# A change to a kernel

A Trainium2 kernel in raw Bass. Each change is traced through the code before it is run; then its result is given, and at the end why.

## The inputs

From the reference program:

~~~python
D_MODEL = 1024
BATCH = 1
SEQ = 512
DEPTH = 1
HEAD_DIM = 64
ATTN_SCALE = HEAD_DIM ** -0.5
QBLK = 128
A_HEADS = 8
A_LATENT = 128
IDX_HEADS = 8
IDX_DIM = 64
IDX_SCALE = (IDX_HEADS * IDX_DIM) ** -0.5
TOPK_MAX = 256
B_HEADS = 4
C_GROUPS = ((128, 1), (512, 4), (2048, 16))
C_HEADS_PER_GROUP = 4
C_HEADS = C_HEADS_PER_GROUP * len(C_GROUPS)
N_BUCKETS = 32
MAX_DISTANCE = 2048
N_BIAS_HEADS = A_HEADS + B_HEADS + C_HEADS
D_FF = -(-8 * D_MODEL // (3 * 256)) * 256
N_BRANCH = 3
IN_SPLITS = (A_HEADS * HEAD_DIM, A_LATENT, IDX_HEADS * IDX_DIM, IDX_DIM, IDX_HEADS,
             B_HEADS * 2 * HEAD_DIM, B_HEADS * 2 * HEAD_DIM, B_HEADS * 2 * HEAD_DIM,
             C_HEADS * HEAD_DIM, C_HEADS * HEAD_DIM, C_HEADS * HEAD_DIM,
             D_MODEL, D_MODEL, D_MODEL)
IN_WIDTH = sum(IN_SPLITS)
EPS = 1e-6
kernel_name = 'hybrid_dsa_diff_dilated_gated_block'
_drawn_inputs = setup_inputs
def setup_inputs(seed: int = 0) -> dict:
    key = jax.random.key(seed)
    ks = jax.random.split(key, 24)
    f32 = jnp.float32
    nrm = lambda k, shape, s: jax.random.normal(k, shape, f32) * s
    gain = lambda k, shape: 1.0 + 0.02 * jax.random.normal(k, shape, f32)
    L, D = DEPTH, D_MODEL
    return {
        'x': nrm(ks[0], (BATCH, SEQ, D), 1.0),
        'c': nrm(ks[1], (BATCH, D), 1.0),
        'w_ada': nrm(ks[2], (L, D, 6 * D), D ** -0.5),
        'b_ada': nrm(ks[3], (L, 6 * D), 0.02),
        'g_norm1': gain(ks[4], (L, D)),
        'w_in': nrm(ks[5], (L, D, IN_WIDTH), D ** -0.5),
        'w_uk': nrm(ks[6], (L, A_HEADS, HEAD_DIM, A_LATENT), HEAD_DIM ** -0.5),
        'w_uv': nrm(ks[7], (L, A_HEADS, A_LATENT, HEAD_DIM), A_LATENT ** -0.5),
        'g_kv': gain(ks[8], (L, A_LATENT)),
        'lam_q1': nrm(ks[9], (L, HEAD_DIM), 0.1),
        'lam_k1': nrm(ks[10], (L, HEAD_DIM), 0.1),
        'lam_q2': nrm(ks[11], (L, HEAD_DIM), 0.1),
        'lam_k2': nrm(ks[12], (L, HEAD_DIM), 0.1),
        'g_subln': gain(ks[13], (L, 2 * HEAD_DIM)),
        'w_branch_a': nrm(ks[14], (L, A_HEADS * HEAD_DIM, D), (A_HEADS * HEAD_DIM) ** -0.5),
        'w_branch_b': nrm(ks[15], (L, B_HEADS * 2 * HEAD_DIM, D), (B_HEADS * 2 * HEAD_DIM) ** -0.5),
        'w_branch_c': nrm(ks[16], (L, C_HEADS_PER_GROUP * HEAD_DIM, D), (C_HEADS_PER_GROUP * HEAD_DIM) ** -0.5),
        'w_out': nrm(ks[17], (L, D, D), D ** -0.5),
        'g_norm2': gain(ks[18], (L, D)),
        'w_gate_up': nrm(ks[19], (L, D, 2 * D_FF), D ** -0.5),
        'w_down': nrm(ks[20], (L, D_FF, D), D_FF ** -0.5),
        'rel_bias': nrm(ks[21], (N_BUCKETS, N_BIAS_HEADS), 0.5),
        'g_final': gain(ks[22], (D,)),
    }
def setup_inputs(seed=0):
    import zlib
    import numpy as np
    out = dict(_drawn_inputs(seed))
    spreads = {}
    factors = {'g_norm1': 4.097,
     'g_kv': 8.0,
     'lam_q1': 22.987,
     'lam_k1': 34.566,
     'lam_k2': 40.128,
     'g_subln': 28.778,
     'g_norm2': 4.641,
     'g_final': 8.138,
     'lam_q2': 8.0}
    for name, (base, spread) in spreads.items():
        noise = np.random.default_rng([zlib.crc32(name.encode()), seed]).standard_normal(out[name].shape)
        drawn = base * np.exp(spread * noise) if base else spread * noise
        out[name] = __import__('jax').numpy.asarray(drawn.astype(out[name].dtype))
    for name, factor in factors.items():
        out[name] = (out[name] * factor).astype(out[name].dtype)
    return out
~~~

## The kernel

This version passes the check below. Parts that the changes do not touch are left out, as marked.

~~~python
from contextlib import ExitStack
import concourse.bass as bass
from concourse import mybir
F32 = mybir.dt.float32
F32R = mybir.dt.float32r
ALU = mybir.AluOpType
ACT = mybir.ActivationFunctionType
P = 128
D = 1024
S = 512
KT = D // P
NBLK = S // P
DH = 64
# ... lines 14 to 16 left out
CW = 256
TOPK = 128
EPS = 1e-6
ATTN_SCALE = DH ** -0.5
# ... lines 21 to 48 left out
    return range(max(transposed_upto(v - 1) + 1, 0), transposed_upto(v) + 1)
def products_at(v):
    return range(max(multiplied_upto(v - 1) + 1, 0), multiplied_upto(v) + 1)
def subs_of(v):
    return [v] if v < MIX_B else [MIX_B + 2 * (v - MIX_B), MIX_B + 2 * (v - MIX_B) + 1]
def mix_of(k):
    return k if k < MIX_B else MIX_B + (k - MIX_B) // 2
def blk_of(v):
    return v // 4 if v < MIX_A else v % 4
def width_of(v):
    if v < MIX_C1:
        return P if v < 4 else 2 * P
# ... lines 61 to 66 stand in the diff
    return (p - 36) // 4 if 36 <= p <= 64 and p % 4 == 0 else None
def ob_at(v):
    return (v - 73) // 4 if 73 <= v <= 85 and (v - 73) % 4 == 0 else None
def dense_at(v):
    if v < MIX_A:
        return ("bqk", v // 4), range(2 * (v % 4), 2 * (v % 4) + 2)
    n, part = divmod(v - MIX_A - 2, 4)
    if 0 <= n < 8 and part < 3:
        return ("bv", n), (range(0, 3), range(3, 6), range(6, 8))[part]
    for n, v0 in enumerate(Z_STEPS):
        if v0 <= v < v0 + 3:
            return ("z", n), (range(0, 3), range(3, 6), range(6, 8))[v - v0]
# ... lines 79 to 85 left out
def attention_tiles():
# ... lines 87 to 90 left out
        if dense_at(v) is not None and 0 in dense_at(v)[1]:
# ... lines 92 to 99 left out
    return {n: TL_ATT + t for t, n in enumerate(names)}
# ... lines 101 to 113 left out
def hybrid_block(nc, a, out):
# ... lines 115 to 119 left out
    with ctx:
        h_hi = place("h_hi", 0, [P, KT, S], F32R)
        h_lo = place("h_lo", 16, [P, KT, S], F32R)
        w_raw = [place(f"w_raw{s}", 32 + 8 * s, [P, KT, CW]) for s in range(2)]
        w_hi = [place(f"w_hi{s}", 48 + 8 * s, [P, KT, CW], F32R) for s in range(2)]
        w_lo = [place(f"w_lo{s}", 64 + 8 * s, [P, KT, CW], F32R) for s in range(2)]
        ident = place("ident", 80, [P, P])
        ones = place("ones", 80.5, [P, P])
        gkv = place("gkv", 81, [P, P])
# ... lines 129 to 131 left out
        junk = [place(f"junk{b}", R + 49 + 4 * b, [P, D]) for b in range(2)]
# ... lines 133 to 142 left out
        aq_T = place("aq_T", R + 0, [P, 4, S])
        kv_T = place("kv_T", R + 8, [P, S])
        kv_nat = place("kv_nat", R + 10, [P, NBLK, P])
# ... lines 146 to 149 left out
        iw_T = place("iw_T", R + 27, [P, S])
        relu_t = [place(f"relu_t{b}", R + at, [P, S]) for b, at in enumerate((21, 23, 29, 31))]
        akv_T = place("akv_T", R + 121.25, [P, S])
        seen = place("seen", R + 101, [P, S])
        cqk = place("cqk", R + 33, [P, 12, S])
        cv = place("cv", R + 57, [P, NBLK, 3 * CW])
# ... lines 156 to 215 left out
        ms_x, rs_x, ms_kv, rs_kv, ms_n, rs_n = (col(4) for _ in range(6))
        ms_b, rs_b, half = col(16), col(16), col(16)
        i_w = col(32)
# ... lines 219 to 224 left out
        tile_ps = [bank("tile_ps0"), bank("tile_ps1")]
        s_ps = [bank("s_ps0"), bank("s_ps1")]
        t_ps = [bank("t_ps0"), bank("t_ps1")]
        o_ps = [bank("o_ps0"), bank("o_ps1")]
# ... lines 229 to 235 left out
        tile_made = [sem("tile_made0"), sem("tile_made1")]
# ... lines 237 to 256 left out
        rows_stored = sem("rows_stored")
# ... lines 258 to 262 left out
        kv_sq = sem("kv_sq")
# ... lines 264 to 267 left out
        pow_in = sem("pow_in")
        pow_out = sem("pow_out")
# ... lines 270 to 275 left out
        akv_t = sem("akv_t")
        kv_norm = sem("kv_norm")
        kvt_made = sem("kvt_made")
        kv_ready = sem("kv_ready")
# ... lines 280 to 284 left out
        idx_relu = sem("idx_relu")
        idx_added = sem("idx_added")
# ... lines 287 to 339 left out
        def wait_tile_made(eng, t, i=0, per=0):
            b, k = use(t, i, per)
            eng.wait_ge(tile_made[b], k + 1)
# ... lines 343 to 346 left out
        def wait_tile_out(eng, t):
            b, k = use(t)
            eng.wait_ge(tile_out[b], k + 1)
# ... lines 350 to 368 left out
        def _(sp):
# ... lines 370 to 406 left out
            sp.wait_ge(akv_t, 1)
# ... lines 408 to 501 left out
        def _(pool):
            pool.memset(ident[:], 0.0).then_inc(pool_seq, 1)
# ... lines 504 to 507 left out
            pool.affine_select(out=ident[:], in_=ident[:], compare_op=ALU.not_equal, fill=1.0, base=0,
# ... lines 509 to 511 left out
            for j, n in enumerate(("lam_q1", "lam_k1", "lam_q2", "lam_k2")):
                pool.dma_start(lamv[:, j, :], a[n].to_broadcast([P, DH])).then_inc(small_in, 16)
            pool.dma_start(gkv[:], a["g_kv"].to_broadcast([P, P])).then_inc(small_in, 16)
# ... lines 515 to 517 left out
            def power(n, dst, src, w):
                pool.wait_ge(pow_in, n)
                pool.tensor_tensor(dst, src, half[:, 0:w], ALU.pow).then_inc(pow_out, 1)
# ... lines 521 to 523 left out
            for r0, n, c0, w, f0 in ((0, 12, ROW_AB, W_AB, FL_AB), (12, 4, ROW_C0, W_C0, FL_C0),
                                     (16, 4, ROW_C1, W_C1, FL_C1), (20, 4, ROW_C2, W_C1, FL_C2)):
                pool.dma_start(row_dram[0, f0:f0 + n * w].rearrange("(n w) -> n w", w=w), brow[r0:r0 + n, c0:c0 + w]) \
                    .then_inc(rows_stored, 16)
            pool.wait_ge(rows_stored, 16 * 4)
            pool.dma_start(rep_dram, row_dram.to_broadcast([P, FL_W])).then_inc(rows_copied, 16)
            power(2, rs_kv, ms_kv, 4)
            def mask_table(v):
# ... lines 532 to 539 left out
                pool.tensor_tensor(tm[v % 2][:, 0:w], table_of(v), score[:, off:off + w], ALU.add) \
                    .then_inc(masked, 1)
            for v in range(MIX_A - 1, MIX_B + 16 + 1):
                if MIX_A <= v + 1 < MIX_B:
                    mask_table(v + 1)
                if MIX_A <= v - 1 < MIX_B:
                    pool.wait_ge(recip_made, v - MIX_A)
                    b = nl_of(v - 1)[0][:, 0:width_of(v - 1)]
                    pool.tensor_scalar(b, b, recip[:, v - 1:v], 1.0, ALU.mult, ALU.mult).then_inc(normed, 1)
                if MIX_B <= v - 1 < N_MIX:
# ... lines 550 to 552 left out
                    pool.tensor_scalar(b, b, recip[:, k:k + 1], neg_lam, ALU.mult, ALU.mult).then_inc(normed, 1)
# ... lines 554 to 557 left out
            def add_squares(m, total, src, made):
                pool.wait_ge(made, m + 1)
                n = 2 + 2 * (total + m)
                if m:
                    pool.tensor_tensor(sq_t[:], src, src, ALU.mult).then_inc(pool_seq, 1)
                    pool.wait_ge(pool_seq, n + 1)
                    pool.tensor_tensor(sq_acc[:], sq_acc[:], sq_t[:], ALU.add).then_inc(pool_seq, 1)
                else:
                    pool.tensor_tensor(sq_acc[:], src, src, ALU.mult).then_inc(pool_seq, 2)
# ... lines 567 to 571 left out
            for kt in range(KT):
# ... lines 573 to 575 left out
                pool.tensor_scalar(n_u[kt % 2][:], n_t[:, kt, :], amp2[:, kt:kt + 1], shift2[:, kt:kt + 1],
                                   ALU.mult, ALU.add).then_inc(n_u_made, 1)
# ... lines 578 to 582 left out
        def _(pe):
            def chunk_ready(n, i=0, per=0):
                s, k = use(n, i, per)
                pe.wait_ge(w_split[s], k + 1)
                return s
            def tile_start(t, i=0, per=0):
                b, k = use(t, i, per)
                if t >= 2:
                    pe.wait_ge(tile_out[b], k)
                return b
            def project(s, t, x_hi, x_lo, kts, m0, mw=P, i=0, per=0, first=True, last=True, ready=None):
                b = tile_start(t, i, per) if first else use(t, i, per)[0]
                for n, (kw, kx) in enumerate(kts):
                    wh, wl = w_hi[s][:, kw, m0:m0 + mw], w_lo[s][:, kw, m0:m0 + mw]
                    start, stop = first and n == 0, last and n == len(kts) - 1
                    if ready is not None:
                        pe.wait_ge(ready, n + 1)
                    pe.matmul(tile_ps[b][0:mw, :], wh, x_hi[:, kx, :], start=start, stop=False)
                    pe.matmul(tile_ps[b][0:mw, :], wh, x_lo[:, kx, :], start=False, stop=False)
                    mm = pe.matmul(tile_ps[b][0:mw, :], wl, x_hi[:, kx, :], start=False, stop=stop)
                if last:
# ... lines 604 to 619 stand in the diff
                    project(s, t + m, *x, kts, m * P, mw[m], i, tper, ready=None if m else ready)
            def mod_columns(sums, n, m0, i=0):
                for m in range(n):
                    mm = pe.matmul(mod_ps[:, bass.ds(m0 + m + 8 * i, 1)], sums[:, m * P:(m + 1) * P], ones[:, 0:1],
                                   start=True, stop=True)
                mm.then_inc(mod_made, 1)
            pe.wait_ge(vec_in, 16 * 6)
            pe.wait_ge(consts, 4)
            pe.transpose(s_ps[0][:, 0:81], prow[0:81, :], ident[0:81, 0:81]).then_inc(pe0, 1)
            pe.wait_ge(oh_in, 32)
            for j in range(3):
                pe.matmul([t_ps[0], t_ps[1], s_ps[1]][j][0:24, :], relb[:, :], onehot[:, j * S:(j + 1) * S],
                          start=True, stop=True).then_inc(pe0, 1)
            pe.wait_ge(x_scaled, NBLK)
            pe.wait_ge(brow_out, 3)
            for kt in range(KT):
                if kt >= 4:
                    pe.wait_ge(xt_read, kt - 3)
                for r in range(NBLK):
                    mm = pe.transpose(xt_bank(kt)[:, r * P:(r + 1) * P], x_nat[:, r, kt * P:(kt + 1) * P], ident[:])
                mm.then_inc(xt_made, 1)
            for g in range(2):
                pe.wait_ge(ada1_added, KT * (g + 1))
                mod_columns(ada1_sum[g], 8, 8 * g)
# ... lines 644 to 670 stand in the diff
                pe.matmul(ps[:, 0:P * (i + 1)], iq_split[:, h, i * P:(i + 1) * P],
# ... lines 672 to 677 stand in the diff
            def turn_values(m):
                wait_tile_out(pe, TL_CV + m)
                if m >= 2:
                    pe.wait_ge(cv_copied, m - 1)
                for r in range(NBLK):
                    mm = pe.transpose(t_ps[m % 2][:, r * P:(r + 1) * P], pt[m % 2][:, r * P:(r + 1) * P], ident[:])
                mm.then_inc(cv_turned, 1)
            s = chunk_ready(12)
            for m in range(2):
                project(s, TL_CV + m, h_hi, h_lo, straight, m * P)
            s = chunk_ready(13)
            project(s, TL_CV + 2, h_hi, h_lo, straight, 0)
            turn_values(0)
            turn_values(1)
            project(s, TL_CV + 3, h_hi, h_lo, straight, P)
# ... lines 693 to 695 left out
            def scores(k):
# ... lines 697 to 710 left out
                elif v < MIX_B:
# ... lines 712 to 714 left out
                    mm = pe.matmul(ps[:, 0:w], qlat[h % 2][:, i * P:(i + 1) * P], kv_T[:, 0:w], start=True, stop=True)
# ... lines 716 to 720 left out
            def transpose_probs(v):
# ... lines 722 to 730 left out
                for j in range(width_of(v) // P):
                    mm = pe.transpose(t_ps[v % 2][:, j * P:(j + 1) * P], src[:, j * P:(j + 1) * P], ident[:])
                mm.then_inc(transposed, 1)
            def times_values(v):
# ... lines 735 to 746 left out
                o, p_t, nj = o_ps[g % 2], pt[v % 2], width_of(v) // P
                for j in range(nj):
                    p_j, flags = p_t[:, j * P:(j + 1) * P], dict(start=j == 0, stop=j == nj - 1)
                    if v < MIX_C1:
                        h, i = v % 4, v // 4
                        mm = pe.matmul(o[:, h * DH:(h + 1) * DH], p_j, cv[:, i + 1 - nj + j, h * DH:(h + 1) * DH],
                                       **flags)
                    elif v < MIX_A:
                        h, r = v % 4, (v - MIX_C1) // 4
                        c0 = CW * (1 + j) + h * DH
                        mm = pe.matmul(o[:, h * DH:(h + 1) * DH], p_j, cv[:, r, c0:c0 + DH], **flags)
                    elif v < MIX_B:
                        i = v % 4
                        mm = pe.matmul(o[:, i * P:(i + 1) * P], kv_nat[:, j, :], p_j, **flags)
# ... lines 761 to 767 left out
            def latent_queries(h):
                b = tile_start(ATT_TILE["qlat", h])
# ... lines 770 to 772 left out
                pe.matmul(tile_ps[b][:], w_uk[d0:d0 + DH, h // 2, :], aq_T[d0:d0 + DH, h // 2, :],
                          start=True, stop=True).then_inc(tile_made[b], 1)
            def up_values(h):
                b = tile_start(ATT_TILE["uv", h])
                pe.wait_ge(olat_in, h + 1)
                pe.matmul(tile_ps[b][0:DH, :], w_uv[:, h, :], olat[:], start=True, stop=True) \
                    .then_inc(tile_made[b], 1)
            def transpose_c(t):
                b = tile_start(ATT_TILE["oc", t])
# ... lines 782 to 784 left out
                mm.then_inc(tile_made[b], 1)
            def transpose_b(h):
# ... lines 787 to 790 left out
                mm.then_inc(tile_made[b], 1)
            def project_z(v):
# ... lines 793 to 795 left out
                project((CH_Z + n // 2) % 2, ATT_TILE["z", n], h_hi, h_lo, [(k, k) for k in kts], n % 2 * P,
                        first=0 in kts, last=KT - 1 in kts)
            def project_b(v):
# ... lines 799 to 802 left out
                if kind == "bqk":
                    project((CH_BQK + n // 2) % 2, t, h_hi, h_lo, [(k, k) for k in kts], n % 2 * P,
                            first=0 in kts, last=KT - 1 in kts)
# ... lines 806 to 808 left out
                for kt in kts:
                    hh, hl = h_hi[:, kt, r * P:(r + 1) * P], h_lo[:, kt, r * P:(r + 1) * P]
# ... lines 811 to 813 left out
                if KT - 1 in kts:
                    mm.then_inc(tile_made[b], 1)
            pe.wait_ge(idx_relu, 24)
            pe.wait_ge(kv_ready, 1)
# ... lines 818 to 866 left out
            for m in range(KT):
                if m % 2 == 0:
                    s = chunk_ready(CH_OUT + m // 2)
                project(s, TL_OUT + m, mg_hi, mg_lo, straight, (m % 2) * P, ready=mg_split if m == 0 else None)
# ... lines 871 to 874 left out
                for r in range(NBLK):
                    mm = pe.transpose(s_ps[m % 2][:, r * P:(r + 1) * P], x_res[:, r, m * P:(m + 1) * P], ident[:])
                mm.then_inc(xr_made, 1)
            def sum_squares(n):
                pe.wait_ge(squared, n)
                for r in range(NBLK):
                    pe.matmul(t_ps[0][:, 8 * r:8 * r + 1], sq_acc[:, r * P:(r + 1) * P], ones[:, 0:1],
                              start=r == 0, stop=False)
                pe.wait_ge(last_sq, n)
                for r in range(NBLK):
                    mm = pe.matmul(t_ps[0][:, 8 * r:8 * r + 1], sq_last[:, r * P:(r + 1) * P], ones[:, 0:1],
# ... lines 886 to 891 left out
            for r in range(NBLK):
                mm = pe.matmul(t_ps[1][:, r * P:(r + 1) * P], ones[:], diag[:, r, :], start=True, stop=True)
            mm.then_inc(rstd_made, 1)
            with pe.Fori(0, 11) as i:
                project_two(CH_GU + 0, TL_GU + 0, i, 2, 4, ready=h2_ready)
                project_two(CH_GU + 1, TL_GU + 2, i, 2, 4)
            pe.wait_ge(f_split, FT)
            for m in range(4):
                for c in range(3):
                    s = chunk_ready(CH_DN + 3 * m + c)
                    kts = [(k, c * KT + k) for k in range(min(KT, FT - c * KT))]
                    for half_ in range(2):
                        mm, _ = project(s, TL_DN + 2 * m + half_, f_hi, f_lo, kts, half_ * P,
                                        first=c == 0, last=c == 2)
                    if c < 2:
                        mm.then_inc(dn_used, 1)
            def untranspose(half_):
                for b in range(NBLK):
                    if half_ == 1 and b == NBLK - 1:
                        pe.wait_ge(o_done[0], 1)
                    for j in range(4):
                        mm = pe.transpose(out_bank(b, half_)[:, j * P:(j + 1) * P],
                                          x2g[:, 4 * half_ + j, b * P:(b + 1) * P], ident[:])
# ... lines 915 to 921 left out
        def _(act):
            def make_hi(n, t_before, i=0, per=0, tper=0, used=None, kt=KT):
                s, k = use(n, i, per)
                act.wait_ge(w_loaded[s], (k + 1) * 16 + (16 if s == 0 and n >= 2 else 0))
                if used is not None:
                    act.wait_ge(dn_used, used)
                elif t_before is not None:
                    wait_tile_made(act, t_before, i, tper)
                nc.scalar.activation(w_hi[s][:, 0:kt, :], w_raw[s][:, 0:kt, :], ACT.Copy).then_inc(w_hi_made[s], 1)
            def evacuate(t, dst, scale=1.0, i=0, per=0, width=S, parts=P):
                wait_tile_made(act, t, i, per)
                b = t % 2
                nc.scalar.activation(dst, tile_ps[b][0:parts, 0:width], ACT.Copy, scale=scale) \
                    .then_inc(tile_out[b], 1)
            act.wait_ge(cols_ready, 1)
            act.activation(c_exp, c_col, ACT.Exp, scale=-1.0).then_inc(c_exp_made, 1)
            for b in range(NBLK):
# ... lines 939 to 942 left out
                act.activation(junk[b % 2][:], x_nat[:, b, :], ACT.Square, scale=D ** -0.5,
                               accum_out=ms_x[:, b:b + 1]).then_inc(x_sq, 1)
            act.wait_ge(pow_out, 1)
            for b in range(NBLK):
                act.activation(x_nat[:, b, :], x_nat[:, b, :], ACT.Copy, scale=rs_x[:, b:b + 1]).then_inc(x_scaled, 1)
            for j, ps in enumerate((t_ps[0], t_ps[1], s_ps[1])):
# ... lines 949 to 953 left out
            make_hi(0, None)
            for kt in range(KT):
                act.wait_ge(h_full_made, kt + 1)
                act.activation(h_hi[:, kt, :], x_T[:, kt, :], ACT.Copy).then_inc(h_hi_made, 1)
            make_hi(1, None)
            act.wait_ge(lam_dot, 1)
            act.activation(lam_e, lam_s, ACT.Exp).then_inc(lam_exped, 1)
            def query_hi(t):
                wait_tile_made(act, t)
                act.activation(iq_split[0:DH, 2 * t, :], tile_ps[t % 2][0:DH, :], ACT.Copy)
                act.activation(iq_split[DH:P, 2 * t + 1, :], tile_ps[t % 2][DH:P, :], ACT.Copy).then_inc(iq_hi_made, 1)
            for t in (0, 1):
                query_hi(t)
            make_hi(2, 1)
            for t in (2, 3):
                query_hi(t)
            make_hi(3, 3)
            evacuate(4, akv_T[:])
            wait_tile_made(act, 5)
            act.activation(ik_hi[0:DH, :], tile_ps[1][0:DH, :], ACT.Copy)
# ... lines 974 to 1000 stand in the diff
                                     tile_ps[t % 2][:].rearrange("p (t r) -> p r t", r=4), ACT.Copy, scale=scale) \
                    .then_inc(tile_out[t % 2], 1)
            for i in range(3):
                for j, scale in enumerate((-ATTN_SCALE, 1.0)):
                    make_hi(CH_CQK + 2 * i + j + 1, TL_CQK + 4 * i + 2 * j - 1)
                    for m in range(2):
                        t, dst = TL_CQK + 4 * i + 2 * j + m, cqk[:, 2 * i + 6 * j + m, :]
                        if i == 0:
                            evacuate(t, dst, scale)
                        else:
                            evacuate_residues(t, dst, scale)
            def copy_turned(m):
                act.wait_ge(cv_turned, m + 1)
                act.activation(cv[:, :, CW + m * P:CW + (m + 1) * P],
                               t_ps[m % 2][:].rearrange("p (r c) -> p r c", r=4), ACT.Copy).then_inc(cv_copied, 1)
            make_hi(13, TL_CV - 1)
# ... lines 1017 to 1019 left out
            make_hi(14, TL_CV + 1)
# ... lines 1021 to 1026 left out
            def exponentials(k):
                act.wait_ge(shifted, k + 1)
                b = nl_of(k)[0][:, 0:width_of(mix_of(k))]
                act.activation(b, b, ACT.Exp, bias=negmax[:, k:k + 1], scale=-1.0,
                               accum_out=expsum[:, k:k + 1]).then_inc(exped, 1)
            def copy_transposed(v):
# ... lines 1033 to 1040 left out
                act.activation(pt[v % 2][:, 0:w], t_ps[v % 2][:, 0:w], ACT.Copy).then_inc(pt_ready, 1)
            def split_hi(name, dst, parts=P, scale=1.0):
                t = ATT_TILE[name]
                wait_tile_made(act, t)
                act.activation(dst, tile_ps[t % 2][0:parts, :], ACT.Copy, scale=scale).then_inc(att_hi, 1)
            for v in range(N_STEP):
                if v and dense_ending_at(v - 1) is not None:
                    kind, n = dense_ending_at(v - 1)
                    if kind == "z":
                        evacuate(ATT_TILE["z", n], z0[:, n, :])
                    elif kind == "bqk":
                        evacuate(ATT_TILE["bqk", n], bqk[:, n // 2 // 2 * 2 + n // 2 % 2 * 4 + n % 2, :],
                                 1.0 if n // 2 % 2 else -ATTN_SCALE)
                    else:
                        evacuate(ATT_TILE["bv", n], bv[:, n % 4, n // 4 * CW:(n // 4 + 1) * CW], width=CW)
# ... lines 1056 to 1065 left out
                if v and chunk_starting_at(v - 1) is not None:
# ... lines 1067 to 1069 left out
                    make_hi(n + 1, before[n] if n in before else ATT_TILE[dense_at(v - 2)[0]],
                            kt=4 if n + 1 == chunk_z(0) + 3 else KT)
                if qlat_at(v) is not None:
                    h = qlat_at(v)
                    evacuate(ATT_TILE["qlat", h], qlat[h % 2][:])
# ... lines 1075 to 1079 left out
                for p in products_at(v):
                    if MIX_A <= p < MIX_B and p % 4 == 3:
# ... lines 1082 to 1085 left out
                        act.activation(olat[:], o_ps[g % 2][:], ACT.Copy).then_inc(olat_in, 1)
                    if MIX_B <= p and p % 4 == 3:
# ... lines 1088 to 1091 left out
                        for i in range(NBLK):
                            act.activation(junk_b[:, i * P:(i + 1) * P], o_ps[g % 2][:, i * P:(i + 1) * P], ACT.Square,
                                           scale=P ** -0.5, accum_out=ms_b[:, 4 * h + i:4 * h + i + 1]) \
# ... lines 1095 to 1098 left out
                if ob_at(v) is not None:
                    split_hi(("ob", ob_at(v)), ob_hi[:, ob_at(v), :], scale=g_sub_s)
# ... lines 1101 to 1137 left out
            for kt in range(KT):
                act.wait_ge(n_made, kt + 1)
                act.activation(h_hi[:, kt, :], n_t[:, kt, :], ACT.Identity, bias=shift2[:, kt:kt + 1],
                               scale=amp2[:, kt:kt + 1]).then_inc(h2_hi_made, 1)
            with act.Fori(0, 11) as i:
                make_hi(CH_GU + 1, TL_GU - 1, i, 2, 4)
                for m in range(2):
# ... lines 1145 to 1147 left out
                    act.activation(silu_t[:, m, :], tile_ps[m][:], ACT.Silu).then_inc(tile_out[m], 1)
                make_hi(CH_GU + 2, TL_GU + 1, i, 2, 4)
# ... lines 1150 to 1153 left out
            for m in range(4):
                for c in range(3):
                    n = CH_DN + 3 * m + c
                    if n + 1 < CH_END:
                        make_hi(n + 1, TL_DN + 2 * m - 1, used=2 * m + c if c else None)
                if m == 0:
                    act.wait_ge(gate2_ready, 1)
                for half_ in range(2):
# ... lines 1162 to 1164 left out
                    evacuate(TL_DN + t, yd_t[half_][:], gate2[:, t:t + 1])
                for half_ in range(2):
                    t = 2 * m + half_
                    act.wait_ge(x2_made, t + 1)
                    act.activation(x2g[:, t, :], x1[:, t, :], ACT.Copy, scale=g_fin[:, t:t + 1]).then_inc(x2g_made, 1)
            act.wait_ge(pow_out, 8)
            for b in range(NBLK):
                act.wait_ge(ot_made[0], b + 1)
                act.activation(o_nat[:, b, 0:512], out_bank(b, 0)[:], ACT.Copy,
                               scale=rs_n[:, b:b + 1]).then_inc(o_done[0], 1)
        @block.vector
        def _(dve):
            steps = [0]
            def link(ins):
                steps[0] += 1
                ins.then_inc(dve_seq, 1)
                dve.wait_ge(dve_seq, steps[0])
            def make_lo(n, i=0, per=0, kt=KT):
                s, k = use(n, i, per)
                dve.wait_ge(w_hi_made[s], k + 1)
                dve.tensor_tensor(w_lo[s][:, 0:kt, :], w_raw[s][:, 0:kt, :], w_hi[s][:, 0:kt, :].bitcast(F32),
                                  ALU.subtract) \
                    .then_inc(w_split[s], 1)
# ... lines 1188 to 1191 left out
            link(dve.tensor_scalar(c_exp, c_exp, 1.0, None, ALU.add))
            link(dve.reciprocal(c_exp, c_exp))
            link(dve.tensor_tensor(c_act, c_exp, c_col, ALU.mult))
            for g in range(2):
                for k in range(KT):
                    n = KT * g + k
                    dve.wait_ge(ada1_in[g][k], 16)
                    if k:
                        dve.wait_ge(ada1_added, n)
                        dve.scalar_tensor_tensor(out=ada1_sum[g][:], in0=ada1[g][k][:], scalar=c_act[:, k:k + 1],
                                                 in1=ada1_sum[g][:], op0=ALU.mult, op1=ALU.add).then_inc(ada1_added, 1)
                    else:
                        dve.tensor_scalar(ada1_sum[g][:], ada1[g][0][:], c_act[:, 0:1], None, ALU.mult) \
                            .then_inc(ada1_added, 1)
                    if n == 1:
                        dve.wait_ge(x_sq, NBLK)
                        dve.tensor_scalar(ms_x, ms_x, EPS, None, ALU.add).then_inc(pow_in, 1)
            make_lo(0)
            dve.wait_ge(mod_made, 2)
            link(dve.tensor_tensor(mod[:, 0:16], mod_ps[:, 0:16], b_ada[:, 0:16], ALU.add))
            link(dve.scalar_tensor_tensor(out=amp1, in0=scale1, scalar=1.0, in1=g_n1, op0=ALU.add, op1=ALU.mult))
            dve.wait_ge(xt_read, KT)
            for kt in range(KT + 1):
                if kt < KT:
                    dve.tensor_scalar(x_T[:, kt, :], x_T[:, kt, :], amp1[:, kt:kt + 1], shift1[:, kt:kt + 1],
                                      ALU.mult, ALU.add).then_inc(h_full_made, 1)
                if kt:
                    k = kt - 1
                    dve.wait_ge(h_hi_made, k + 1)
                    dve.tensor_tensor(h_lo[:, k, :], x_T[:, k, :], h_hi[:, k, :].bitcast(F32), ALU.subtract) \
                        .then_inc(h_ready, 1)
            make_lo(1)
            dve.wait_ge(small_in, 16 * 5)
            for j in range(2):
                ins = dve.tensor_tensor_reduce(out=lamj[:, j, :], in0=lamv[:, 2 * j, :], in1=lamv[:, 2 * j + 1, :],
                                               scale=1.0, scalar=0.0, op0=ALU.mult, op1=ALU.add,
                                               accum_out=lam_s[:, j:j + 1])
            ins.then_inc(lam_dot, 1)
            dve.tensor_scalar(g_sub_s, g_sub, 1.0 - LAM_INIT, None, ALU.mult)
            dve.wait_ge(lam_exped, 1)
            link(dve.tensor_tensor(neg_lam, lam_e[:, 1:2], lam_e[:, 0:1], ALU.subtract))
            dve.tensor_scalar(neg_lam, neg_lam, -LAM_INIT, None, ALU.add)
            def query_lo(t):
                dve.wait_ge(iq_hi_made, t + 1)
                for h, (d0, d1) in ((2 * t, (0, DH)), (2 * t + 1, (DH, 0))):
                    ins = dve.tensor_tensor(iq_split[d1:d1 + DH, h, :], tile_ps[t % 2][d0:d0 + DH, :],
                                            iq_split[d0:d0 + DH, h, :].bitcast(F32), ALU.subtract)
                ins.then_inc(tile_out[t % 2], 1)
            for n in (2, 3):
                query_lo(2 * n - 4)
                query_lo(2 * n - 3)
                make_lo(n)
            dve.wait_ge(ik_hi_made, 1)
            for d1 in (0, DH):
                ins = dve.tensor_tensor(ik_lo[d1:d1 + DH, :], tile_ps[1][0:DH, :], ik_hi[0:DH, :].bitcast(F32),
# ... lines 1247 to 1268 stand in the diff
                dve.wait_ge(idx_relu, n + 1)
                if h:
                    dve.wait_ge(idx_added, n - 2)
# ... lines 1272 to 1277 stand in the diff
                before = {}
                for _ in range(4):
                    for blk in group:
                        c0, w = blocks[blk]
                        if blk in before:
                            dve.wait_ge(topk_seq, before[blk] + per * i)
                            if per:
                                dve.sem_inc(topk_step, 1)
                        dve.max(top8[:, 8 * blk - 8:8 * blk], score[:, c0:c0 + w]).then_inc(topk_seq, 1)
                        n += 1
                        before[blk] = n
                    for blk in group:
                        c0, w = blocks[blk]
                        dve.wait_ge(topk_seq, before[blk] + per * i)
                        if per:
                            dve.sem_inc(topk_step, 1)
                        dve.match_replace(out=score[:, c0:c0 + w], in_to_replace=top8[:, 8 * blk - 8:8 * blk],
                                          in_values=score[:, c0:c0 + w], imm_value=TAKEN).then_inc(topk_seq, 1)
                        n += 1
# ... lines 1297 to 1302 stand in the diff
                select_keys((1, 2), 0, 16, i, 24)
                make_lo(CH_CQK + 2, i, 2)
                select_keys((3,), 16, 8, i, 24)
            make_lo(13)
            select_keys((1, 2), 72, 16)
            make_lo(14)
            select_keys((3,), 88, 8)
            dve.tensor_scalar(score[:], score[:], (TAKEN + UNSEEN) / 2, BIG, ALU.is_gt, ALU.mult) \
                .then_inc(mask_ready, 1)
            def shift(k):
                v = mix_of(k)
                w = width_of(v)
# ... lines 1315 to 1333 left out
                dve.tensor_tensor_reduce(out=b[:, 0:w], in0=s_ps[k % 2][:, 0:w], in1=table, scale=1.0, scalar=3e38,
                                         op0=ALU.add, op1=ALU.min, accum_out=negmax[:, k:k + 1]) \
                    .then_inc(shifted, 1)
            def split_lo(n, name, dst, hi, parts=P, scale=None):
                t = ATT_TILE[name]
                dve.wait_ge(att_hi, n + 1)
                src = tile_ps[t % 2][0:parts, :]
                if scale is None:
                    dve.tensor_tensor(dst, src, hi.bitcast(F32), ALU.subtract).then_inc(tile_out[t % 2], 1)
                else:
                    dve.scalar_tensor_tensor(out=dst, in0=src, scalar=scale, in1=hi.bitcast(F32), op0=ALU.mult,
                                             op1=ALU.subtract).then_inc(tile_out[t % 2], 1)
            n_split = 0
            for v in range(N_STEP):
# ... lines 1348 to 1355 left out
                if v >= 2 and chunk_starting_at(v - 2) is not None:
                    n = chunk_starting_at(v - 2) + 1
                    make_lo(n, kt=4 if n == chunk_z(0) + 3 else KT)
# ... lines 1359 to 1367 left out
                if MIX_B <= v - 1 < N_MIX:
# ... lines 1369 to 1372 left out
                    dve.scalar_tensor_tensor(out=b0, in0=b0, scalar=recip[:, k0:k0 + 1], in1=b1, op0=ALU.mult,
                                             op1=ALU.add).then_inc(mixed, 1)
                for p in products_at(v):
                    if p < MIX_A and p % 4 == 3:
# ... lines 1377 to 1379 left out
                        dve.tensor_copy(dst, o_ps[g % 2][:, 0:CW]).then_inc(o_read[g % 2], 1)
# ... lines 1381 to 1390 left out
                if v == 41:
                    dve.wait_ge(far_in, 16)
                    link(dve.tensor_tensor(by_head(c_den), by_head(negmax[:, 0:16]), far_m, ALU.min))
# ... lines 1394 to 1396 left out
                if v == 43:
                    dve.wait_ge(c_exped, 1)
                    dve.tensor_tensor(c_wgt[:, 0:16], c_exp2[:, 0:16], expsum[:, 0:16], ALU.mult)
                    link(dve.tensor_tensor(by_head(c_wgt[:, 16:32]), by_head(c_exp2[:, 16:32]), far_s, ALU.mult))
                    link(dve.tensor_tensor(c_den, c_wgt[:, 0:16], c_wgt[:, 16:32], ALU.add))
                    link(dve.reciprocal(c_den, c_den))
                    for g in range(2):
                        ins = dve.tensor_tensor(c_wgt[:, 16 * g:16 * g + 16], c_exp2[:, 16 * g:16 * g + 16], c_den,
                                                ALU.mult)
                    link(ins)
                if 43 <= v < 43 + NBLK:
                    b = v - 43
                    for g, o in enumerate((o_near[:, b, :], o_far[:, b, 0:CW])):
                        o_h = o.rearrange("p (h e) -> p h e", e=DH)
                        w_h = c_wgt[:, 16 * g + 4 * b:16 * g + 4 * b + 4].unsqueeze(2).to_broadcast([P, 4, DH])
                        ins = dve.tensor_tensor(o_h, o_h, w_h, ALU.mult)
# ... lines 1413 to 1416 left out
                if v >= 71 and (v - 71) % 4 == 0 and h < B_H:
                    dve.wait_ge(ob_sq, 4 * h + 4)
                    cols4 = ms_b[:, 4 * h:4 * h + 4]
                    dve.tensor_scalar(cols4, cols4, EPS, None, ALU.add).then_inc(pow_in, 1)
                h = (v - 72) // 4
                if v >= 72 and (v - 72) % 4 == 0 and h < B_H:
                    g = MIX_B // 4 + h
                    dve.wait_ge(pow_out, 3 + h)
# ... lines 1425 to 1428 left out
                    for i in range(NBLK):
                        ins = dve.tensor_scalar(olat[:, i * P:(i + 1) * P], o_ps[g % 2][:, i * P:(i + 1) * P],
                                                rs_b[:, 4 * h + i:4 * h + i + 1], None, ALU.mult)
                    ins.then_inc(ob_scaled, 1)
# ... lines 1433 to 1441 left out
            def product(t, dst, gate):
                wait_tile_made(dve, t)
                dve.tensor_tensor(dst, tile_ps[t % 2][:], gate, ALU.mult).then_inc(tile_out[t % 2], 1)
            def add_ada2(n, j):
                b = j % 2
                dve.wait_ge(ada2_in[b], 32 * n + 16 * (j // 2 + 1))
                for k in range(2 * j, 2 * j + 2):
                    if k:
                        dve.wait_ge(ada2_added, 8 * n + k)
                        dve.scalar_tensor_tensor(out=ada2_sum[:], in0=ada2[b][:, k % 2, :], scalar=c_act[:, k:k + 1],
                                                 in1=ada2_sum[:], op0=ALU.mult, op1=ALU.add).then_inc(ada2_added, 1)
# ... lines 1453 to 1462 left out
            def merge_two(g):
                for m in range(2):
                    dve.wait_ge(tile_out[m], use(tile_z(g) + (8 if g else 2) + m)[1] + 1)
                    dve.tensor_tensor(mg[:, m, :], mg[:, m, :], gate_t[:, m, :], ALU.add).then_inc(gate_seq, 1)
            def merge_three(g, t0, gate):
# ... lines 1468 to 1470 left out
                for m in range(2):
                    wait_tile_out(dve, t0 + m)
                    dve.tensor_tensor(mg[:, m, :], mg[:, m, :], gate_t[:, m, :], ALU.add).then_inc(merged, 1)
# ... lines 1474 to 1511 left out
            def add_ada3(k):
                if k % 2 == 0:
                    dve.wait_ge(ada3_in[k // 2], 16)
                if k:
                    dve.wait_ge(ada3_added, k)
                    dve.scalar_tensor_tensor(out=ada3_sum[:], in0=ada3[:, k, :], scalar=c_act[:, k:k + 1],
                                             in1=ada3_sum[:], op0=ALU.mult, op1=ALU.add).then_inc(ada3_added, 1)
# ... lines 1519 to 1521 left out
            for m in range(KT):
# ... lines 1523 to 1529 left out
                dve.tensor_tensor(x1[:, m, :], s_ps[m % 2][:], y_t[m % 2][:], ALU.add).then_inc(x1_made, 1)
            def mean_square(n):
                dve.wait_ge([x1_made, x2_made][n - 1], KT)
                dve.tensor_tensor(sq_last[:], x1[:, KT - 1, :], x1[:, KT - 1, :], ALU.mult).then_inc(last_sq, 1)
                dve.wait_ge(ssq_made, n)
                sums = t_ps[0][:, 0:8 * NBLK].rearrange("p (r e) -> p r e", e=8)[:, :, 0]
                dve.tensor_scalar(ms_n, sums, 1.0 / D, EPS, ALU.mult, ALU.add).then_inc(pow_in, 1)
            mean_square(1)
            dve.wait_ge(pow_out, 7)
            for b in range(NBLK):
                ins = dve.tensor_scalar(diag[:, b, :], ident[:], rs_n[:, b:b + 1], None, ALU.mult)
            ins.then_inc(diag_made, 1)
            dve.wait_ge(rstd_made, 1)
            for kt in range(KT + 2):
                if kt < KT:
                    dve.tensor_tensor(n_t[:, kt, :], x1[:, kt, :], t_ps[1][:], ALU.mult).then_inc(n_made, 1)
# ... lines 1546 to 1552 left out
            dve.tensor_tensor(mod[:, 40:48], mod_ps[:, 40:48], b_ada[:, 40:48], ALU.add).then_inc(gate2_ready, 1)
# ... lines 1554 to 1567 left out
            for m in range(4):
# ... lines 1569 to 1571 left out
                for half_ in range(2):
                    t = 2 * m + half_
                    wait_tile_out(dve, TL_DN + t)
                    dve.tensor_tensor(x1[:, t, :], x1[:, t, :], yd_t[half_][:], ALU.add).then_inc(x2_made, 1)
            mean_square(2)
            dve.wait_ge(pow_out, 8)
            for b in range(NBLK):
                dve.wait_ge(ot_made[1], b + 1)
                dve.tensor_scalar(o_nat[:, b, 512:1024], out_bank(b, 1)[:], rs_n[:, b:b + 1], None,
                                  ALU.mult).then_inc(o_done[1], 1)
# ... lines 1582 to 1619 left out
~~~

## The check

Each version is built for the chip and then run in the instruction-level simulator with its race detector on. The run must end, and the outputs must be finite and agree with the reference within bounds. A version can fail by a data race, a semaphore race, a deadlock, NaN or inf, wrong values, a read of memory that it has not written, or a refusal by the build. The simulator fills memory that was never written with NaN and refuses most reads of bytes that still belong to an earlier tile.

## Change 1, to the kernel above

~~~diff
--- before.py
+++ after.py
@@ -61,6 +61,8 @@
     if v < MIX_A:
         return 2 * P
     return P * (v % 4 + 1)
+def index_steps(t):
+    return range(4 * (t - 7), 4 * (t - 7) + 4) if t < 10 else range(12 + 3 * (t - 10), 15 + 3 * (t - 10))
 def qlat_at(v):
     return (v - 30) // 4 if 30 <= v < 62 and (v - 30) % 4 == 0 else None
 def uv_after(p):
@@ -604,16 +606,6 @@
                     mm.then_inc(tile_made[b], 1)
                 return mm, b
             straight = [(k, k) for k in range(KT)]
-            def project_values(n, t):
-                s = chunk_ready(n)
-                for r in range(NBLK):
-                    b = tile_start(t + r)
-                    for kt in range(KT):
-                        hh, hl = h_hi[:, kt, r * P:(r + 1) * P], h_lo[:, kt, r * P:(r + 1) * P]
-                        pe.matmul(tile_ps[b][:, 0:CW], hh, w_hi[s][:, kt, :], start=kt == 0, stop=False)
-                        pe.matmul(tile_ps[b][:, 0:CW], hh, w_lo[s][:, kt, :], start=False, stop=False)
-                        mm = pe.matmul(tile_ps[b][:, 0:CW], hl, w_hi[s][:, kt, :], start=False, stop=kt == KT - 1)
-                    mm.then_inc(tile_made[b], 1)
             def project_two(n, t, i=0, per=0, tper=0, mw=(P, P), x=(h_hi, h_lo), kts=straight, ready=None):
                 s = chunk_ready(n, i, per)
                 for m in range(2):
@@ -644,27 +636,8 @@
             project_two(0, 0, ready=h_ready)
             project_two(1, 2)
             project_two(2, 4, mw=(P, 72))
-            project_two(3, 6)
-            project_two(4, 8)
-            wait_tile_out(pe, 4)
-            for r in range(NBLK):
-                mm = pe.transpose(t_ps[0][:, r * P:(r + 1) * P], akv_T[:, r * P:(r + 1) * P], ident[:])
-            mm.then_inc(akv_t, 1)
-            wait_tile_out(pe, 5)
-            for r in range(NBLK):
-                mm = pe.transpose(t_ps[1][:, 8 * r:8 * r + 8], iw_T[64:72, r * P:(r + 1) * P], ident[64:72, 64:72])
-            mm.then_inc(akv_t, 1)
-            project_values(5, 10)
-            pe.wait_ge(kv_norm, 1)
-            for r in range(NBLK):
-                mm = pe.transpose(t_ps[0][:, r * P:(r + 1) * P], kv_nat[:, r, :], ident[:])
-            mm.then_inc(kvt_made, 1)
-            wait_tile_out(pe, 2)
-            wait_tile_out(pe, 3)
-            for n in range(24):
+            def index_scores(n):
                 h, i = n // 3, n % 3 + 1
-                if n == 2:
-                    pe.wait_ge(kv_ready, 1)
                 if n >= 4:
                     pe.wait_ge(idx_relu, n - 3)
                 ps = [s_ps[0], s_ps[1], t_ps[0], t_ps[1]][n % 4]
@@ -672,6 +645,38 @@
                           ik_hi[:, 0:P * (i + 1)], start=True, stop=False)
                 pe.matmul(ps[:, 0:P * (i + 1)], iq_split[:, h, i * P:(i + 1) * P],
                           ik_lo[:, 0:P * (i + 1)], start=False, stop=True).then_inc(idx_made, 1)
+            s = chunk_ready(3)
+            project(s, 6, h_hi, h_lo, straight, 0)
+            wait_tile_out(pe, 5)
+            for r in range(NBLK):
+                mm = pe.transpose(o_ps[0][:, 8 * r:8 * r + 8], iw_T[64:72, r * P:(r + 1) * P], ident[64:72, 64:72])
+            mm.then_inc(akv_t, 1)
+            wait_tile_out(pe, 4)
+            for r in range(NBLK):
+                mm = pe.transpose(o_ps[1][:, r * P:(r + 1) * P], akv_T[:, r * P:(r + 1) * P], ident[:])
+            mm.then_inc(akv_t, 1)
+            for t in (7, 8, 9):
+                if t == 8:
+                    s = chunk_ready(4)
+                for q, n in enumerate(index_steps(t)):
+                    project(s, t, h_hi, h_lo, straight[2 * q:2 * q + 2], t % 2 * P, first=q == 0, last=q == 3)
+                    index_scores(n)
+            s = chunk_ready(5)
+            for r in range(NBLK):
+                b = tile_start(10 + r)
+                for q, n in enumerate(index_steps(10 + r)):
+                    for kt in (range(0, 3), range(3, 6), range(6, 8))[q]:
+                        hh, hl = h_hi[:, kt, r * P:(r + 1) * P], h_lo[:, kt, r * P:(r + 1) * P]
+                        pe.matmul(tile_ps[b][:, 0:CW], hh, w_hi[s][:, kt, :], start=kt == 0, stop=False)
+                        pe.matmul(tile_ps[b][:, 0:CW], hh, w_lo[s][:, kt, :], start=False, stop=False)
+                        mm = pe.matmul(tile_ps[b][:, 0:CW], hl, w_hi[s][:, kt, :], start=False, stop=kt == KT - 1)
+                    if q == 2:
+                        mm.then_inc(tile_made[b], 1)
+                    index_scores(n)
+            pe.wait_ge(kv_norm, 1)
+            for r in range(NBLK):
+                mm = pe.transpose(o_ps[1][:, r * P:(r + 1) * P], kv_nat[:, r, :], ident[:])
+            mm.then_inc(kvt_made, 1)
             with pe.Fori(0, 3) as i:
                 for j in range(2):
                     project_two(CH_CQK + j, TL_CQK + 2 * j, i, 2, 4)
@@ -974,27 +979,33 @@
             act.activation(ik_hi[DH:P, :], tile_ps[1][0:DH, :], ACT.Copy)
             act.activation(iw_T[64:72, :], tile_ps[1][64:72, :], ACT.Copy, scale=IDX_SCALE).then_inc(ik_hi_made, 1)
             make_hi(4, 5)
-            for t in (6, 7):
-                evacuate(t, aq_T[:, t - 6, :], -ATTN_SCALE)
-            make_hi(5, 7)
-            for t in (8, 9):
-                evacuate(t, aq_T[:, t - 6, :], -ATTN_SCALE)
-            act.wait_ge(akv_t, 1)
-            for b in range(NBLK):
-                blk = slice(b * P, (b + 1) * P)
-                act.activation(junk[0][:, blk], t_ps[0][:, blk], ACT.Square, scale=P ** -0.5,
-                               accum_out=ms_kv[:, b:b + 1]).then_inc(kv_sq, 1)
-            make_hi(6, 9)
-            act.wait_ge(rows_stored, 16 * 4)
-            for r in range(NBLK):
-                evacuate(10 + r, cv[:, r, 0:CW], width=CW)
-            for n in range(24):
+            def index_relu(n):
                 w = P * (n % 3 + 2)
                 act.wait_ge(idx_made, n + 1)
                 if n >= 4:
                     act.wait_ge(idx_added, n - 3)
                 act.activation(relu_t[n % 4][:, 0:w], [s_ps[0], s_ps[1], t_ps[0], t_ps[1]][n % 4][:, 0:w], ACT.Relu) \
                     .then_inc(idx_relu, 1)
+            evacuate(6, aq_T[:, 0, :], -ATTN_SCALE)
+            for t in (7, 8, 9):
+                for n in index_steps(t)[0:3]:
+                    index_relu(n)
+                evacuate(t, aq_T[:, t - 6, :], -ATTN_SCALE)
+                index_relu(index_steps(t)[3])
+                if t == 7:
+                    make_hi(5, 7)
+            act.wait_ge(akv_t, 2)
+            for b in range(NBLK):
+                blk = slice(b * P, (b + 1) * P)
+                act.activation(junk[0][:, blk], o_ps[1][:, blk], ACT.Square, scale=P ** -0.5,
+                               accum_out=ms_kv[:, b:b + 1]).then_inc(kv_sq, 1)
+            make_hi(6, 9)
+            act.wait_ge(rows_stored, 16 * 4)
+            for r in range(NBLK):
+                for n in index_steps(10 + r)[0:2]:
+                    index_relu(n)
+                evacuate(10 + r, cv[:, r, 0:CW], width=CW)
+                index_relu(index_steps(10 + r)[2])
             def evacuate_residues(t, dst, scale=1.0):
                 wait_tile_made(act, t)
                 nc.scalar.activation(dst.rearrange("p (r t) -> p r t", r=4),
@@ -1247,22 +1258,11 @@
                                         ALU.subtract)
             ins.then_inc(tile_out[1], 1)
             make_lo(4)
-            make_lo(5)
-            dve.wait_ge(akv_t, 2)
-            dve.tensor_copy(i_w, t_ps[1][:, 0:32])
-            dve.wait_ge(kv_sq, NBLK)
-            dve.tensor_scalar(ms_kv, ms_kv, EPS, None, ALU.add).then_inc(pow_in, 1)
-            dve.wait_ge(pow_out, 2)
-            for b in range(NBLK):
-                ins = dve.scalar_tensor_tensor(out=kv_nat[:, b, :], in0=t_ps[0][:, b * P:(b + 1) * P],
-                                               scalar=rs_kv[:, b:b + 1], in1=gkv[:], op0=ALU.mult, op1=ALU.mult)
-            ins.then_inc(kv_norm, 1)
-            make_lo(6)
-            dve.wait_ge(kvt_made, 1)
-            dve.tensor_copy(kv_T[:], t_ps[0][:]).then_inc(kv_ready, 1)
+            dve.wait_ge(akv_t, 1)
+            link(dve.tensor_copy(i_w, o_ps[0][:, 0:32]))
             dve.wait_ge(seen_made, 1)
             blocks = {i: (P * i * (i + 1) // 2 - P, P * (i + 1)) for i in (1, 2, 3)}
-            for n in range(24):
+            def index_add(n):
                 h, i = n // 3, n % 3 + 1
                 c0, w = blocks[i]
                 acc = score[:, c0:c0 + w]
@@ -1272,6 +1272,22 @@
                 dve.scalar_tensor_tensor(out=acc, in0=relu_t[n % 4][:, 0:w], scalar=i_w[:, 8 * i + h:8 * i + h + 1],
                                          in1=acc if h else seen[:, S - w:S], op0=ALU.mult, op1=ALU.add) \
                     .then_inc(idx_added, 1)
+            for n in range(24):
+                index_add(n)
+                if n == 4:
+                    make_lo(5)
+                if n == 12:
+                    dve.wait_ge(kv_sq, NBLK)
+                    dve.tensor_scalar(ms_kv, ms_kv, EPS, None, ALU.add).then_inc(pow_in, 1)
+                if n == 13:
+                    make_lo(6)
+                if n == 17:
+                    dve.wait_ge(pow_out, 2)
+                    for b in range(NBLK):
+                        ins = dve.scalar_tensor_tensor(out=kv_nat[:, b, :], in0=o_ps[1][:, b * P:(b + 1) * P],
+                                                       scalar=rs_kv[:, b:b + 1], in1=gkv[:], op0=ALU.mult,
+                                                       op1=ALU.mult)
+                    ins.then_inc(kv_norm, 1)
             dve.wait_ge(idx_added, 24)
             def select_keys(group, done, n_ops, i=0, per=0):
                 n = done
@@ -1297,6 +1313,8 @@
                         before[blk] = n
                 assert n == done + n_ops
                 dve.wait_ge(topk_seq, n + per * i)
+            dve.wait_ge(kvt_made, 1)
+            dve.tensor_copy(kv_T[:], o_ps[1][:]).then_inc(kv_ready, 1)
             assert TOPK == 8 * 4 * (3 + 1)
             with dve.Fori(0, 3) as i:
                 make_lo(CH_CQK + 1, i, 2)
~~~

### Trace

1. Hunks in order.
 - `index_steps(t)`: tiles 7 to 13 mapped to index steps 0..23.
 - `project_values` is removed.
 - PE: `index_scores` becomes a function. The small iw transposes go to `o_ps[0]`, the akv transposes to `o_ps[1]`, and the order of their two `akv_t` increments is swapped. Index steps are interleaved with tiles 7..13. kv_nat is transposed into `o_ps[1]`. The waits on tiles 2 and 3 and the `kv_ready` wait at n == 2 go.
 - ACT: relus are interleaved with evacuations, the squares read `o_ps[1]`, and the wait becomes `akv_t` 2.
 - DVE: `i_w` comes from `o_ps[0]` under `akv_t` 1; `make_lo(5)`, `make_lo(6)` and the kv norm move inside the 24 adds.
 - DVE: `kv_T` is copied from `o_ps[1]` after the adds.

2. Do the steps cover 0..23 once? t=7 gives 0..3, t=8 gives 4..7, t=9 gives 8..11. Then t=10 gives 12..14, t=11 gives 15..17, t=12 gives 18..20, t=13 gives 21..23. The twelve plus twelve match `range(24)` on DVE. For t=7..9, `straight[2*q:2*q+2]` with q=0..3 covers kt 0..7, with start at q=0 and stop at q=3. For r tiles the ranges 0..2, 3..5, 6..7 cover eight, and `tile_made` comes at q == 2. An accumulation in `tile_ps` is interleaved with groups in s_ps/t_ps; those are other banks, so no `first_mm` clears its bits.

3. Are `iq_split`, `ik_hi` and `ik_lo` ready at index 0? `wait_tile_out(pe, 5)` is `tile_out[1] >= 3`, covering tiles 1, 3, 5; tile 5 is released by the DVE `ik_lo` instruction after `ik_hi_made`. `wait_tile_out(pe, 4)` is `tile_out[0] >= 3`, covering tiles 0, 2, 4. Tile 4 could only start at `tile_out[0] >= 2`, so both query_lo writes precede it. The removed waits on tiles 2 and 3 are subsumed.

4. Bank reuse by index steps. n=4 writes `s_ps[0]` after `idx_relu >= 1`, and n=23 writes `t_ps[1]` after 20. Relu n=4 overwrites `relu_t[0]` after `idx_added >= 1`. DVE add n=3 reads the accumulator left by n=0 with `idx_added >= 1` waited. The t_ps banks no longer hold akv or kv data, so dropping `kv_ready` at n == 2 loses nothing there.

5. `o_ps[1]` chain. PE writes akv, ACT squares after `akv_t >= 2`, and DVE reads it after `kv_sq` reaches 4 and `pow_out` 2. PE overwrites after `kv_norm`, and DVE reads again after `kvt_made`. Later attention products stand behind the retained `pe.wait_ge(kv_ready, 1)`. `i_w` is linked, so the first add sees it. Earlier users of these banks ended before `h_ready`, as far as printed lines show; the aliases of `mod_ps` and `xt_bank` are left out.

6. Could the queues lock?
 - First trip: PE projects tile 6, transposes, then does tile 7 with idx 0..3. ACT evacuates 6, relus 0..2, evacuates 7, relus 3, then `make_hi(5, 7)`. DVE adds 0..4; add 4 needs relu 4, which follows make_hi 5; then `make_lo(5)`.
 - PE idx 7 needs relu 4, which needs add 0. Fine.
 - Middle: ACT after relu 11 does the squares, then `make_hi(6, 9)`, whose tile 9 is made before PE idx 11. Relu 12 and 13 follow, then DVE add 12, EPS add, add 13, `make_lo(6)`.
 - At DVE n == 17, `pow_out` 2 needs the Pool `power(2)`, already fed at n == 12.
 - Last: PE idx 23 needs relu 20, which needs 17 adds. `kv_norm` comes after add 17. Relu 23 needs 20 adds, and DVE reaches them. No cycle appears.

7. Weight slots. `make_hi(5, 7)` overwrites slot 1 only after tile 7, the last user of chunk 3. `make_hi(6, 9)` does the same for chunk 4 with tile 9. `make_lo` follows each through `w_hi_made`. These hold.

8. Who else waits on `akv_t`? The SP block keeps `sp.wait_ge(akv_t, 1)`. Before the change the first increment sat on the last transpose of `akv_T`, so count 1 meant that `akv_T` at R+121.25, 2 KiB, had been read. Now count 1 sits on the last transpose of `iw_T`, into `o_ps[0]`. The four transposes that read `akv_T` follow it, after `wait_tile_out(pe, 4)`, and only they raise the count to 2.

9. What can SP need from count 1? SP issues DMAs and cannot reach PSUM (the Trainium skill's PSUM page), so the wait does not protect t_ps. In the old order it did not cover the `iw_T` transposes either. What it showed was that PE had finished reading `akv_T`. A following load into bytes shared with `akv_T` would no longer be held behind PE's reads by this wait, and nothing printed orders those reads with it. PE queue order does not make count 1 cover them: its increment comes before those reads. The following DMA at line 408 is left out, so its destination is not confirmed. The wait's meaning nonetheless changed while its text did not.

10. Earlier writes. `relu_t` at R+21, 23, 29, 31 and `score` are now written before ACT's `rows_stored` wait, where formerly they came after it. Whether `brow` shares those bytes is left out. `iw_T` at R+27..29 and `aq_T` at R+0..8 do not meet `relu_t`. `junk[0]` at R+49 is read by nobody and lies under `cqk`, written later by the same engine, as before.

11. Weighing. Arithmetic, counts, banks and progress close. The outstanding fault is the stale threshold of step 9: swapped increments with an unchanged SP wait at 1, likely letting a load write `akv_T`'s bytes while PE's transposes are unordered with it. A second, weaker possibility of the same kind is the early relu and score writes. The forecast is a data race on SBUF; if the hidden load lies elsewhere, the version would pass.

Verdict before the run: it fails with a data race (chance of passing: 30 in 100).

### Result

The version passed the check. It also gave the right result on a Trainium2 chip.

## Why change 1 passed

A near version failed with a data race:

~~~text
RaceCondition: Single-core race (core 0)
READ(cst_60) without proper synchronization with prior op WRITE(cst_60) which is DVE instruction #63, but this READ is only synchronized with DVE instructions through #61.
Prior Instruction I-6042 : DVE TensorCopy wait:S[akv_t]>=1 out=[dt.float32@cst_60_set+234:[[768, 128], [1, 32]]] in=[dt.float32@o_ps0_set:[[512, 128], [1, 32]]] 
[cut]
~~~

From that version to this one:

~~~diff
--- before.py
+++ after.py
@@ -1260,5 +1260,5 @@
             make_lo(4)
             dve.wait_ge(akv_t, 1)
-            dve.tensor_copy(i_w, o_ps[0][:, 0:32])
+            link(dve.tensor_copy(i_w, o_ps[0][:, 0:32]))
             dve.wait_ge(seen_made, 1)
             blocks = {i: (P * i * (i + 1) // 2 - P, P * (i + 1)) for i in (1, 2, 3)}
~~~

The place most easily broken is the handover of `i_w`. In the kernel before the change, the unlinked copy of `i_w` was followed by the `ms_kv` add with `pow_in`, the wait `dve.wait_ge(pow_out, 2)`, the kv norm and the wait on `kvt_made`. The round trip through Pool likely ordered the copy before any add. The change moves all of that to n == 12, n == 17 and after the adds, so add 0 reads `scalar=i_w[:, 8 * i + h:8 * i + h + 1]` soon after the copy. Its waits on `seen_made` and `idx_relu` say nothing about that copy.

`link(dve.tensor_copy(i_w, o_ps[0][:, 0:32]))` closes this: it increments `dve_seq` and makes DVE wait for it. The near version has the bare copy. Its message names writer I-6042, the copy from `o_ps0`, as DVE #63, while the read is synchronized only through #61. The reader is likely the first add. The deciding rule: a VectorE read of what an earlier VectorE instruction wrote needs a wait or an explicit drain that covers the write; the VectorE skill page adds that a per-partition scalar was measured stale in the next op without a semaphore.

The `o_ps[1]` chain holds through `akv_t` 2, `kv_sq`, `pow_out` 2, `kv_norm` and `kvt_made`.

The trace in hindsight. The forecast went wrong between steps 9 and 11. From the unchanged `sp.wait_ge(akv_t, 1)` step 9 raised a load that writes the bytes of `akv_T`, and it said itself that the destination is not confirmed. No printed line shows such a load, and the run found no such race. The printed code supported only a question: a changed meaning of count 1 is harmful only if a destination overlaps reads that come later. Step 9's account of the old meaning, the end of the `akv_T` reads, was too narrow. The old first increment followed `project_two(4, 8)` as well, while the new one follows the four `iw_T` transposes and certifies those reads. Step 11 then ranked this open question as the likely fault.

Step 6 is off by one twice. PE index 7 waits for `idx_relu` 4, which is relu 3, not relu 4. Index 23 waits for 20, which is relu 19, and that needs 16 adds. Its conclusion still stands. Step 5 closed `i_w` correctly but in half a line, without noting that the old `pow_out` wait had left the path. The second possibility, early relu and score writes, did not show in the run either.

To carry over. When a reorder moves waits away from between a VectorE write and a VectorE read of a per-partition scalar, check that a wait or an explicit drain still covers the write's completion. When two increments of one semaphore swap order, treat a remaining wait as a data race only once the bytes or the PSUM bank it guards are identified and no other wait or drain orders the accesses to them.
